# A change to a kernel

A Trainium2 kernel in raw Bass. Each change is traced through the code before it is run; then its result is given, and at the end why.

## The inputs

From the reference program:

~~~python
D_MODEL = 1024
BATCH = 1
SEQ = 256
DEPTH = 1
N_META = 16
BLOCK_Q = 128
EPS = 1e-6
MLA_HEADS = 8
MLA_Q_RANK = 256
MLA_KV_RANK = 256
MLA_NOPE_DIM = 64
MLA_ROPE_DIM = 32
MLA_V_DIM = 64
MLA_QK_DIM = MLA_NOPE_DIM + MLA_ROPE_DIM
ROPE_THETA = 10000.0
DIFF_HEADS = 4
DIFF_HEAD_DIM = 64
DIFF_V_DIM = 2 * DIFF_HEAD_DIM
DIFF_QK_WIDTH = DIFF_HEADS * 2 * DIFF_HEAD_DIM
DIFF_V_WIDTH = DIFF_HEADS * DIFF_V_DIM
NUM_BUCKETS = 32
MAX_DISTANCE = 128
_S1 = MLA_Q_RANK
_S2 = _S1 + MLA_KV_RANK
_S3 = _S2 + MLA_ROPE_DIM
_S4 = _S3 + DIFF_QK_WIDTH
_S5 = _S4 + DIFF_QK_WIDTH
IN_WIDTH = _S5 + DIFF_V_WIDTH
IN_SPLITS = (_S1, _S2, _S3, _S4, _S5)
MIX_WIDTH = MLA_HEADS * MLA_V_DIM + DIFF_V_WIDTH
PEER_HEADS = 8
PEER_N_KEYS = 128
PEER_N_EXPERTS = PEER_N_KEYS * PEER_N_KEYS
PEER_TOPK = 16
PEER_QUERY_DIM = 256
PEER_SUBKEY_DIM = PEER_QUERY_DIM // 2
PEER_CHUNK = 128
MEM_LEN = 256
HEAD_DIM = 64
CONV_CH = D_MODEL // 4
MOBA_WIDTH = D_MODEL // 2
GLA_WIDTH = D_MODEL // 4
def setup_inputs(seed=0):
    out = dict(first_inputs(seed))
    for name, value in second_inputs(seed + 1).items():
        if name != "x":
            out[name + "_2"] = value
    return out
def setup_inputs(seed=0):
    import zlib
    import numpy as np
    out = dict(_drawn_inputs(seed))
    spreads = {}
    factors = {'mla_q_norm': 5.27,
     'mla_kv_norm': 4.521,
     'mla_qk_norm_q': 5.222,
     'mla_qk_norm_k': 5.171,
     'sc_conv_b_2': 6.914,
     'gla_b_gate_2': 8.0,
     'gla_norm_g_2': 4.787,
     'norm_xattn_g_2': 8.0,
     'norm_mem_g_2': 8.0,
     'ffn_conv_b_2': 27.752,
     'norm_ffn_g_2': 8.0}
    for name, (base, spread) in spreads.items():
        noise = np.random.default_rng([zlib.crc32(name.encode()), seed]).standard_normal(out[name].shape)
        drawn = base * np.exp(spread * noise) if base else spread * noise
        out[name] = __import__('jax').numpy.asarray(drawn.astype(out[name].dtype))
    for name, factor in factors.items():
        out[name] = (out[name] * factor).astype(out[name].dtype)
    return out
~~~

## The kernel

This version passes the check below. Parts that the changes do not touch are left out, as marked.

~~~python
from contextlib import ExitStack
import math
import numpy as np
import concourse.bass as bass
from concourse import mybir
F32 = mybir.dt.float32
F32R = mybir.dt.float32r
U32 = mybir.dt.uint32
ALU = mybir.AluOpType
ACT = mybir.ActivationFunctionType
AX = mybir.AxisListType
P = 128
D = 1024
KT = D // P
NQ = 256
# ... lines 16 to 21 left out
QK, NOPE, ROPE, HEADS = 96, 64, 32, 8
DH = 4
# ... lines 24 to 27 left out
PH, NKEYS, TOPK = 8, 128, 16
EARLY = 64
SOFT_AT = 5
EARLY_G = 32
MH, GH, GDK, GDV, CHUNK = 8, 4, 32, 64, 64
# ... lines 33 to 37 left out
B_MEM = B_IN + 17
B_OUT = B_MEM + 4
B_QUERY = B_OUT + KT
B_EARLY = B_QUERY + 4 * PH
B_BESIDE = B_QUERY + 2 * PH + EARLY - EARLY_G
B_V = B_QUERY + 2 * PH + EARLY
B_PEER = B_V + EARLY
B_IN2 = B_PEER + 2 * (NKEYS - EARLY)
B_OUT2 = B_IN2 + 25
B_XQ = B_OUT2 + KT
B_XO = B_XQ + 2
B_FFN = B_XO + 2
N_BLOCKS = B_FFN + 3 * FT
assert N_BLOCKS % RING == 0
# ... lines 52 to 64 left out
def taken(n):
    return n + 1 if n < B_MEM else n + 1 - (B_OUT - B_MEM)
def lo_owner(n):
    if B_MEM <= n < B_OUT:
        return None
    return "pool" if B_QUERY <= n <= B_V or n % 2 == 0 else "dve"
class At:
    def __init__(self, first, i=0, stride=0):
        self.first, self.i, self.stride = first, i, stride
    def plus(self, k):
        return At(self.first + k, self.i, self.stride)
    def mod(self, m):
        assert self.stride % m == 0
        return self.first % m
    def div(self, m):
        assert self.stride % m == 0
        return self.value(self.first // m, self.stride // m)
    def value(self, first=None, stride=None):
        first = self.first if first is None else first
        stride = self.stride if stride is None else stride
        return first + self.i * stride if stride else first
def build(nc, dram):
    ctx = ExitStack()
    with ctx:
# ... lines 89 to 91 left out
        def sem(name):
            if name not in sems:
                sems[name] = ctx.enter_context(nc.semaphore(name))
            return sems[name]
# ... lines 96 to 102 left out
        ones = sb("ones", [P, P])
# ... lines 104 to 110 left out
        ps = ctx.enter_context(nc.psum_tensor("ps", [P, 8, 512], F32))
        cursor = [0]
        def area(*shape, rows=P):
# ... lines 114 to 116 left out
            assert cursor[0] <= NKEYS * NQ, cursor[0]
# ... lines 118 to 121 left out
        sq = area(KT * NK)
# ... lines 123 to 189 left out
        soft = area(2, PH, TOPK)
# ... lines 191 to 222 left out
        soft_hk, best_hk = rows_of(soft), rows_of(best)
        soft_flat = soft.rearrange("p a b c -> p (a b c)")
# ... lines 225 to 243 left out
        def x_k(part, k, T):
            return x_op[:, part, k * T:(k + 1) * T]
        def x_all(part, T):
            return x_op[:, part, 0:KT * T]
# ... lines 248 to 255 left out
        M_IN = 0
        M_OUT = M_IN + 17
        M_QUERY = M_OUT + KT
        M_PEER = M_QUERY + 2 * PH + EARLY
        M_IN2 = M_PEER
        M_OUT2 = M_IN2 + 25
        M_XQ = M_OUT2 + KT
        M_XO = M_XQ + 2
        M_FFN = M_XO + 2
        R_ATTN, R_MEM, R_PEER, R_MIX, R_XATTN, R_FFN, R_FINAL = range(7)
        DEFERRED = (R_XATTN, R_FFN)
# ... lines 267 to 280 left out
        U_MLA, U_DIFF, U_MOBA, U_X = (0, HEADS, HEADS + 2 * DH, HEADS + 2 * DH + MH)
        U_END = U_X + XH
# ... lines 283 to 301 left out
        def _(sp):
# ... lines 303 to 307 left out
            def next_load(n):
                if B_MEM <= n.first - RING < B_OUT:
# ... lines 310 to 315 left out
            def store(c, m):
                sp.wait_ge(sem("bank_free"), m.value())
# ... lines 318 to 322 left out
            for n in range(RING, B_EARLY + LOADS_AHEAD):
                next_load(At(n))
                w = n - LOADS_AHEAD - B_QUERY
                if w >= 0 and early(w) is not None:
# ... lines 327 to 362 left out
        def _(pool):
# ... lines 364 to 368 left out
            def los(a, b):
                for n in range(a, b):
                    if lo_owner(n) == "pool":
                        lo(At(n))
            def norm_lo(r, T):
                for k in range(1, KT, 2):
# ... lines 375 to 380 stand in the diff
                    s = scores_sb[:, u % 3, :, 0:n]
                    pool.wait_ge(sem("row_inverse"), u + 1)
                    ins = pool.tensor_tensor(s, s, row_inv[:, u % 3, :].unsqueeze(2).to_broadcast([P, 2, n]), ALU.mult)
                    if x["kind"] == "diff" and x["map"] == 1:
                        ins.then_inc(sem("map_scaled"), 1)
                        pool.wait_ge(sem("map_scaled"), x["head"] + 1)
                        ins = pool.tensor_tensor(s, s, scores_sb[:, (u - 1) % 3, :, 0:n], ALU.add)
                    ins.then_inc(sem("probs_normed"), 1)
            pool.memset(ones[:, :], 1.0).then_inc(sem("ones_set"), 1)
# ... lines 390 to 395 left out
            los(B_IN, B_IN + 1)
            norm_lo(R_ATTN, NK)
            los(B_IN + 1, B_IN + 9)
# ... lines 399 to 401 left out
            pool.tensor_tensor(rope_a[:, :, 0:NQ], q_mla,
                               con("cos", QK, cst)[:, N_META:NK].unsqueeze(1).to_broadcast([QK, HEADS, NQ]),
                               ALU.mult).then_inc(sem("rope_cos"), 1)
            los(B_IN + 9, B_MEM)
            pool.wait_ge(sem("bias_loaded"), 16 * 2 * DH)
            pool.tensor_tensor(
# ... lines 408 to 414 stand in the diff
                for j in range(RING):
                    lo(At(B_QUERY + j, i, RING))
            def even(first, end):
                first += first % 2
                rounds = (end - first) // RING
                with pool.Fori(0, rounds) as i:
                    for j in range(0, RING, 2):
                        lo(At(first + j, i, RING))
                los(first + RING * rounds, end)
            lo(At(B_V))
            even(B_V + 1, B_IN2 + 2)
# ... lines 426 to 432 stand in the diff
        def _(act):
            def hi(n):
                s = n.mod(RING)
                act.wait_ge(sem(f"raw_loaded{s}"), n.div(RING) * 16 + 16)
                if n.first >= RING:
# ... lines 438 to 445 left out
            def evacuate(n, m, dst, rows=P, T=NQ, scale=1.0):
                act.wait_ge(sem("block_used"), n + 1)
                act.activation(dst, ps[0:rows, m % 2, 0:T], ACT.Copy, scale=scale).then_inc(sem("bank_free"), 1)
            def squares(src, k, T, n=1):
                act.activation(sq[:, k * T:(k + n) * T], src, ACT.Square).then_inc(sem("rms_squares"), n)
            def root(r, T, bank=2):
                act.wait_ge(sem("rms_sum"), r + 1)
                act.activation(rt[:, 0:T], ps[:, bank, 0:T], ACT.Sqrt, scale=1.0 / D, bias=E_MODEL).then_inc(sem("rms_root"), 1)
            def norm_hi(r, T, n):
                if n:
                    act.wait_ge(sem("block_used"), n)
                for k in range(KT):
                    act.wait_ge(sem("rms_xf"), normed(r) + k + 1)
                    act.activation(x_k(0, k, T), xf[:, k * T:(k + 1) * T], ACT.Copy).then_inc(sem("rms_hi"), 1)
            def gained_hi(r, gain, tiles):
                for k in tiles:
# ... lines 462 to 487 left out
            def evacuate_in(j):
# ... lines 489 to 502 left out
                ins.then_inc(sem("bank_free"), 1)
            def lat_squares(w):
                src, n = ((proj[:, 0:2, N_META:NK], NQ), (proj[:, 2:4, :], NK))[w]
                act.wait_ge(sem("bank_free"), M_IN + 2 * w + 2)
# ... lines 507 to 517 left out
            def k_out(w):
                act.wait_ge(sem("k_product"), w + 1)
                act.activation(sq[0:NOPE, 4 * w * NK:4 * (w + 1) * NK].rearrange("p (h n) -> p h n", h=4),
# ... lines 521 to 532 left out
            act.wait_ge(sem("rms_sum"), R_MEM + 1)
# ... lines 534 to 589 left out
            def soft(u):
                n = units[u]["keys"]
                act.wait_ge(sem("max_ready"), u + 1)
                kind, h = units[u]["kind"], units[u]["head"]
                for t in range(2):
                    s = scores_sb[:, u % 3, t, 0:n]
                    src = ps[:, 2 + 2 * (u % 2) + t, 0:n] if kind == "xattn" else s
                    ins = act.activation(s, src, ACT.Exp, scale=rq[:, 0, t, h:h + 1] if kind == "mla" else 1.0,
                                         bias=row_max[:, u % 3, t:t + 1], accum_out=row_sum[:, u % 3, t:t + 1])
                ins.then_inc(sem("exp_done"), 1)
# ... lines 600 to 605 left out
            def head_out(u):
                kind, h, o = units[u]["kind"], units[u]["head"], units[u]["out"]
                act.wait_ge(sem("out_done"), o + 1)
                if kind == "diff":
                    act.activation(sq[:, h * NQ:(h + 1) * NQ], ps[:, out_bank(o), 0:NQ], ACT.Square).then_inc(sem("sub_squares"), 1)
                    dst, src = o_diff[:, h, :], ps[:, out_bank(o), 0:NQ]
                else:
# ... lines 613 to 621 stand in the diff
                    if p is not None and units[p]["out"] is not None:
                        probs_out(p)
                    if s in MEMORY_AT:
                        memory_out(MEMORY_AT.index(s))
                    if s in OUT_HI_AT:
                        his(B_OUT + OUT_HI_AT[s])
            attention(U_MLA, U_MOBA)
# ... lines 629 to 635 left out
            his(B_OUT + 4)
            for j in range(KT):
                his(B_OUT + j + 4)
                act.wait_ge(sem("bank_free"), M_OUT + j + 1)
# ... lines 640 to 643 left out
            root(R_PEER, NQ)
            norm_hi(R_PEER, NQ, B_QUERY)
            act.wait_ge(sem("mem_stored"), 16)
            def early(c, m):
                act.wait_ge(sem("block_used"), m.plus(B_QUERY - M_QUERY + 1).value())
                if c.first >= RING:
                    act.wait_ge(sem(f"early_stored{c.mod(RING)}"), c.div(RING) * 16)
                act.activation(a_out[:, c.mod(RING), :], ps[:, m.mod(2), 0:NQ], ACT.Gelu).then_inc(sem("bank_free"), 1)
            for w in range(4 * PH):
                his(B_QUERY + w + 3)
                if w % 2 == 0:
                    evacuate(B_QUERY + w, M_QUERY + w, q_peer[:, w // 2, :])
                else:
                    early(At(w // 2), At(M_QUERY + w))
            for w in range(4 * PH, B_BESIDE - B_QUERY):
                his(B_QUERY + w + 3)
                early(At(w - 2 * PH), At(M_QUERY + w))
                if w == 4 * PH + SOFT_AT:
                    act.wait_ge(sem("soft_in"), 1)
# ... lines 663 to 696 left out
            ahead[0] = B_IN2 - 1
            chunk(At(NKEYS - EARLY - 2))
            his(B_IN2)
# ... lines 700 to 708 left out
            his(B_IN2 + 2)
            residual_squares(0)
            root(R_MIX, NQ)
            norm_hi(R_MIX, NQ, B_IN2)
            def evacuate_in2(j):
                while at_in2[0] <= j:
                    k = at_in2[0]
                    his(B_IN2 + k + 3)
                    tile = IN2_ORDER[k]
                    evacuate(B_IN2 + k, M_IN2 + k, proj2[:, tile, :], scale=0.125 if 6 <= tile < 10 else 1.0)
                    at_in2[0] += 1
            at_in2 = [0]
            evacuate_in2(1)
# ... lines 722 to 727 left out
            evacuate_in2(2)
            act.wait_ge(sem("gate_step"), 2)
            act.activation(z2, z2, ACT.Ln, bias=E_ONE).then_inc(sem("gate_ln"), 1)
            evacuate_in2(3)
# ... lines 732 to 734 left out
            for n in range(NCH):
                last = csum[:, CHUNK * n + CHUNK - 1:CHUNK * n + CHUNK]
                act.activation(e_end[:, CHUNK * n:CHUNK * n + CHUNK], csum[:, CHUNK * n:CHUNK * n + CHUNK], ACT.Exp,
                               scale=-1.0, bias=last)
                ins = act.activation(decay[:, n:n + 1], last, ACT.Exp)
            ins.then_inc(sem("gla_exp"), 1)
            evacuate_in2(6)
            act.wait_ge(sem("bank_free"), M_IN2 + 7)
# ... lines 743 to 746 left out
            evacuate_in2(9)
            act.wait_ge(sem("gla_out"), 1)
            act.activation(sq[:, 0:2 * NQ].rearrange("p (a b) -> p a b", a=2), ps[:, 2:4, 0:NQ], ACT.Square
                           ).then_inc(sem("gla_squares"), 1)
            act.activation(o_gla, ps[:, 2:4, 0:NQ], ACT.Copy).then_inc(sem("gla_o"), 1)
# ... lines 752 to 762 stand in the diff
                squares(res[:, j, :], j, NQ)
            act.wait_ge(sem("block_used"), B_XQ)
            gained_hi(R_XATTN, "xattn", range(KT))
            root(R_XATTN, NQ)
            his(B_FFN + 2)
            attention(U_X, U_END)
            his(B_FFN + 2)
            act.wait_ge(sem("block_used"), B_FFN)
            for b in range(2):
                act.wait_ge(sem("bank_free"), M_XO + b + 1)
                gained_hi(R_FFN, "ffn2", range(4 * b, 4 * b + 4))
            his(B_FFN + 3)
# ... lines 775 to 779 left out
            def taps(p):
                for half, buf in enumerate((conv_a, conv_g)):
                    act.wait_ge(sem("bank_free"), p.value(M_FFN + 2 * p.first + half + 1, 2 * p.stride))
# ... lines 783 to 789 left out
            def tile(p):
                n = At(B_FFN + 3 * p.first + 3, p.i, 3 * p.stride)
# ... lines 792 to 796 left out
            his(B_FFN + 3)
# ... lines 798 to 811 left out
        def _(dve):
# ... lines 813 to 823 left out
            def los(upto):
                while ahead[0] < min(upto, N_BLOCKS):
                    if lo_owner(ahead[0]) == "dve":
                        lo(At(ahead[0]))
                    ahead[0] += 1
            def norm(r, src, gain, T, operand=True):
                dve.wait_ge(sem("rms_root"), r + 1)
                step(dve.reciprocal(rb[:, 0:T], rt[:, 0:T]))
                def lower(k):
                    dve.wait_ge(sem("rms_hi"), KT * (operands(r) - 1) + k + 1)
                    dve.tensor_tensor(x_k(1, k, T), xf[:, k * T:(k + 1) * T], x_k(0, k, T).bitcast(F32), ALU.subtract
                                      ).then_inc(sem("x_even"), 1)
                for k in range(KT):
                    dve.scalar_tensor_tensor(out=xf[:, k * T:(k + 1) * T], in0=src[:, k, :], scalar=pcol(gain, k),
                                             in1=rb[:, 0:T], op0=ALU.mult, op1=ALU.mult).then_inc(sem("rms_xf"), 1)
# ... lines 839 to 867 left out
            los(B_IN + 4)
# ... lines 869 to 884 left out
            los(B_IN + 6)
            latent_norm(1)
            los(B_IN + 8)
            dve.wait_ge(sem("bank_free"), M_IN + 5)
# ... lines 889 to 891 left out
            los(B_IN + 10)
# ... lines 893 to 897 left out
            los(B_IN + 12)
            dve.wait_ge(sem("qk_turned_read"), 1)
            dve.tensor_tensor(q_mla, q_mla, rope_a[:, :, 0:NQ], ALU.add).then_inc(sem("q_ready"), 1)
# ... lines 901 to 905 left out
            dve.tensor_tensor(rope_k, rope_k, rope_kc, ALU.add).then_inc(sem("rope_k_ready"), 1)
            los(B_IN + 14)
# ... lines 908 to 923 left out
            los(B_IN + 16)
            key_scale(1)
            los(B_MEM)
# ... lines 927 to 934 left out
            step(dve.tensor_scalar(lam[:, 7:8], lam[:, 6:7], -LAMBDA_INIT, None, ALU.add))
            dve.wait_ge(sem("q_ready"), 2)
            def soft_in(u):
                x = units[u]
                n, b = x["keys"], 2 + 2 * (u % 2)
                s = scores_sb[:, u % 3, :, 0:n]
                src = ps[:, b:b + 2, 0:n]
                dve.wait_ge(sem("scores_done"), u + 1)
                if u >= 3:
                    dve.wait_ge(sem("probs_turned"), sum(1 for v in units[:u - 2] if v["out"] is not None))
                    if units[u - 3]["out"] is None:
                        dve.wait_ge(sem("probs_normed"), u - 1)
                h, m = x["head"], row_inv[:, u % 3, :]
                if x["kind"] == "mla":
                    mask = con("mask", at=cst).rearrange("p (t k) -> p t k", t=2)
                    for t in range(2):
                        ins = dve.tensor_tensor_reduce(s[:, t], src[:, t], mask[:, t], 1.0, -3.0e38, ALU.add, ALU.max, m[:, t:t + 1])
                    ins.then_inc(sem("scores_read"), 1)
                    dve.wait_ge(sem("scores_read"), u + 1)
                    dve.scalar_tensor_tensor(out=row_max[:, u % 3, :], in0=m, scalar=-1.0, in1=rq[:, 0, :, h], op0=ALU.mult,
                                             op1=ALU.mult).then_inc(sem("max_ready"), 1)
                    return
                if x["kind"] == "diff":
                    if u == U_DIFF:
                        dve.wait_ge(sem("bias_ready"), 1)
                    for t in range(2):
                        ins = dve.scalar_tensor_tensor(out=s[:, t], in0=src[:, t], scalar=rq[:, 1, t, 2 * h + x["map"]:2 * h + x["map"] + 1],
                                                       in1=bias[:, h, t], op0=ALU.mult, op1=ALU.add)
                elif x["kind"] == "moba":
                    rel = con("rel", at=cst2).rearrange("p (t k) -> p t k", t=2)
                    ins = dve.scalar_tensor_tensor(out=s, in0=rel, scalar=2.0 ** (-8.0 * (h + 1) / MH), in1=src,
                                                   op0=ALU.mult, op1=ALU.add)
                if x["kind"] == "xattn":
                    s = src
                else:
                    ins.then_inc(sem("scores_read"), 1)
                    dve.wait_ge(sem("scores_read"), u + 1)
                step(dve.tensor_reduce(m, s, AX.X, ALU.max))
                dve.tensor_scalar(row_max[:, u % 3, :], m, -1.0, None, ALU.mult).then_inc(sem("max_ready"), 1)
# ... lines 974 to 981 left out
            def finish(u):
                x, o = units[u], units[u]["out"]
                if o is None or x["kind"] == "diff":
                    return
                rows = slice(64 * (x["head"] % 2), 64 * (x["head"] % 2) + 64)
                k = x["head"] // 2 + (2 if x["kind"] == "moba" else 0)
# ... lines 988 to 997 stand in the diff
                    if p is not None:
                        inverse(p)
                    before = o
                    if s == OUT_LO_AT:
                        los(B_OUT + 1)
                finish(before)
            attention(U_MLA, U_MOBA)
# ... lines 1005 to 1018 left out
            def add_residual(n, m, dst, src):
                dve.wait_ge(sem("block_used"), n + 1)
                dve.tensor_tensor(dst, ps[:, m % 2, 0:NQ], src, ALU.add).then_inc(sem("bank_free"), 1)
            for k in range(KT):
                los(min(B_OUT + k + 3, B_QUERY))
                add_residual(B_OUT + k, M_OUT + k, res[:, k, :], h_t[:, k, N_META:NK])
            dve.wait_ge(sem("bank_free"), M_QUERY)
            norm(R_PEER, res, "ffn", NQ)
# ... lines 1027 to 1039 left out
            for j in range(2 * PH):
# ... lines 1041 to 1043 left out
                if j % 2:
                    h = j // 2
                    dve.wait_ge(sem("key_scores_read"), j + 1)
                    for t in range(2):
                        ins = dve.tensor_tensor(cand[:, t, :].rearrange("p (a b) -> p a b", a=TOPK),
                                                top_v[:, t, j - 1, :].unsqueeze(2).to_broadcast([P, TOPK, TOPK]),
                                                top_v[:, t, j, :].unsqueeze(1).to_broadcast([P, TOPK, TOPK]), ALU.add)
# ... lines 1051 to 1053 left out
            dve.tensor_tensor(soft_hk, best_hk, best_hk[:, :, 0:1].to_broadcast([P, 2 * PH, TOPK]), ALU.subtract
                              ).then_inc(sem("soft_in"), 1)
# ... lines 1056 to 1060 left out
            for half in range(2):
                for t in range(2):
# ... lines 1063 to 1067 left out
                    ins = dve.tensor_reduce(expert[:, half, t].rearrange("p a b -> p (a b)"), hits, AX.X, ALU.add)
                    step(ins)
            dve.wait_ge(sem("soft_exp"), 1)
            step(dve.tensor_reduce(soft_s.rearrange("p a b -> p (a b)"), soft_hk, AX.X, ALU.add))
# ... lines 1072 to 1113 left out
            los(B_V + 2)
            dve.wait_ge(sem("bank_free"), M_PEER)
# ... lines 1116 to 1122 left out
            los(B_PEER + 3)
# ... lines 1124 to 1130 left out
            ahead[0] = B_IN2 - 1
            chunk(At(NKEYS - EARLY - 2))
            los(B_IN2)
            chunk(At(NKEYS - EARLY - 1))
            def add_sum(r):
                for b in range(4):
                    if b < 3:
                        dve.wait_ge(sem("sum_ready"), 3 * r + b + 1)
                    else:
                        dve.wait_ge(sem("block_used"), (B_IN2, N_BLOCKS)[r])
                    two = flat2(res[:, 2 * b:2 * b + 2, :])
                    dve.tensor_tensor(two, ps[:, 4 + b, :], two, ALU.add).then_inc(sem("res_ready"), 1)
            los(B_IN2 + 2)
            add_sum(0)
            norm(R_MIX, res, "mix", NQ)
            los(B_IN2 + 5)
# ... lines 1147 to 1150 left out
            for n in range(NCH):
                c = slice(CHUNK * n, CHUNK * n + CHUNK)
                ins = dve.tensor_tensor_scan(csum[:, c], ones[:, 0:CHUNK], log_a[:, c], 0.0, ALU.mult, ALU.add)
            ins.then_inc(sem("csum_ready"), 1)
            los(B_IN2 + 6)
            dve.wait_ge(sem("gla_exp"), 2)
            dve.wait_ge(sem("bank_free"), M_IN2 + 3)
# ... lines 1158 to 1162 left out
            los(B_IN2 + 9)
# ... lines 1164 to 1169 left out
            for n in range(NCH - 1):
                dve.wait_ge(sem("gla_update"), n + 1)
                step(dve.tensor_tensor(upd[:, n, :], ps[:, 2 + n % 2, 0:256], con("gblk", at=cst2), ALU.mult))
                ins = dve.scalar_tensor_tensor(out=state[:, n + 1, :], in0=state[:, n, :], scalar=decay[:, n:n + 1],
                                               in1=upd[:, n, :], op0=ALU.mult, op1=ALU.add)
                ins.then_inc(sem("gla_state"), 1)
                dve.wait_ge(sem("gla_state"), n + 1)
                los(B_IN2 + 10 + n)
            los(B_IN2 + 13)
# ... lines 1179 to 1181 left out
            los(B_IN2 + 15)
# ... lines 1183 to 1189 left out
            los(B_IN2 + 20)
            dve.wait_ge(sem("bank_free"), M_IN2 + 17)
            step(dve.tensor_tensor(flat2(conv_u), flat2(proj2[:, 2:4, :]), flat2(proj2[:, 4:6, :]), ALU.mult))
            for t in range(2):
                w = [pcol("scw", 3 * t + j) for j in range(3)]
                step(dve.tensor_scalar(conv_y[:, t, :], conv_u[:, t, :], w[2], pcol("scb", t), ALU.mult, ALU.add))
                for back in (1, 2):
                    step(dve.scalar_tensor_tensor(out=conv_y[:, t, back:NQ], in0=conv_u[:, t, 0:NQ - back], scalar=w[2 - back],
# ... lines 1198 to 1209 stand in the diff
            dve.wait_ge(sem("bank_free"), M_XQ)
            gained_lo(R_XATTN, "xattn")
            los(B_XQ + 2)
            inverse_root(R_XATTN)
            for j in range(2):
                dve.wait_ge(sem("block_used"), B_XQ + j + 1)
                dve.scalar_tensor_tensor(out=q_x[:, j, :], in0=ps[:, (M_XQ + j) % 2, 0:NQ], scalar=0.125, in1=rb[:, 0:NQ],
                                         op0=ALU.mult, op1=ALU.mult).then_inc(sem("bank_free"), 1)
                los(B_XQ + j + 3)
            attention(U_X, U_END)
            for b in range(2):
                dve.wait_ge(sem("block_used"), B_XO + b + 1)
                four = flat2(res[:, 4 * b:4 * b + 4, :])
                dve.tensor_tensor(four, banks(2 * b, 2), four, ALU.add).then_inc(sem("bank_free"), 1)
            los(B_FFN + 2)
            dve.wait_ge(sem("bank_free"), M_FFN)
            gained_lo(R_FFN, "ffn2")
            inverse_root(R_FFN)
            def scale(p, half):
                done = B_FFN + 1 + half if p.first == 0 else B_FFN + 3 * p.first + half
                dve.wait_ge(sem("block_used"), p.value(done, 3 * p.stride))
                dve.tensor_tensor(up_out[:, half, p.mod(2), :], ps[:, half, 0:NQ], rb[:, 0:NQ], ALU.mult
                                  ).then_inc(sem("bank_free"), 1)
            def conv(p):
                for half, buf in enumerate((conv_a, conv_g)):
                    dve.wait_ge(sem("tap_done"), p.value(2 * p.first + half + 1, 2 * p.stride))
                    for back, done in ((1, "conv_step"), (2, "conv_done")):
                        a = PARAMS["cw"][0] + 3 * half + 2 - back
                        dve.scalar_tensor_tensor(out=buf[:, p.mod(2), back:NQ], in0=up_out[:, half, p.mod(2), 0:NQ - back],
                                                 scalar=par[:, bass.ds(p.value(a + 6 * p.first, 6 * p.stride), 1)],
                                                 in1=buf[:, p.mod(2), back:NQ], op0=ALU.mult, op1=ALU.add
# ... lines 1241 to 1243 left out
            def gate(p):
# ... lines 1245 to 1249 left out
                if p.first >= 2:
                    dve.wait_ge(sem("block_used"), p.value(B_FFN + 3 * (p.first - 2) + 5, 3 * p.stride))
# ... lines 1252 to 1255 left out
            def tile(p):
                n = At(B_FFN + 3 * p.first + 3, p.i, 3 * p.stride)
# ... lines 1258 to 1267 left out
            los(B_FFN + 3)
# ... lines 1269 to 1275 left out
            gate(At(FT - 1))
            add_sum(1)
            norm(R_FINAL, res, "final", NQ, operand=False)
        @block.tensor
        def _(pe):
            def parts(s, wa, wb, k_hi, k_lo):
# ... lines 1282 to 1288 stand in the diff
                        pe.wait_ge(*free)
                for k in tiles:
# ... lines 1291 to 1298 stand in the diff
            def projections(n, m, count, T=NQ, ready=None):
                for j in range(count):
                    project(At(n + j), (m + j) % 2, T, bank_free(m + j), ready if j == 0 else None)
            def norm_sum(r, k, T, bank=2):
                pe.wait_ge(sem("rms_squares"), KT * r + k + 1)
                mm = pe.matmul(ps[:, bank, 0:T], ones[:, :], sq[:, k * T:(k + 1) * T], start=(k == 0), stop=(k == KT - 1))
                if k == KT - 1:
                    mm.then_inc(sem("rms_sum"), 1)
            def norm(r, T, bank=2):
                for k in range(KT):
# ... lines 1309 to 1326 stand in the diff
                    mm = pe.matmul(ps[0:rows, b + a // 512, 0:e - a], stationary, src[:, a:e], start=True, stop=True)
                return mm
            pe.wait_ge(sem("ones_set"), 1)
            norm(R_ATTN, NK)
            def project_in(j):
                projections(B_IN + j, M_IN + j, 1, NK, operand(R_ATTN) if j == 0 else None)
# ... lines 1333 to 1338 left out
            def latent_sum(w):
                n = (NQ, NK)[w]
                pe.wait_ge(sem("lat_squares"), w + 1)
                for k in range(2):
                    a = w * 2 * NQ + k * n
                    mm = pe.matmul(ps[:, 2 + w, 0:n], ones[:, :], lat_sq[:, a:a + n], start=(k == 0), stop=(k == 1))
# ... lines 1345 to 1408 left out
            pe.matmul(ps[0:8, 3, 0:NK], ones[NOPE:QK, 0:8], rope_sq, start=True, stop=False)
            for h in range(HEADS):
                mm = pe.matmul(ps[0:8, 3, 0:NK], one_in[0:NOPE, 7 - h:15 - h], sq[0:NOPE, h * NK:(h + 1) * NK],
# ... lines 1412 to 1415 left out
            pe.wait_ge(sem("bank_free"), M_IN + 9)
            for t in range(2):
                for h in range(HEADS):
                    a = h * NQ + P * t
                    pe.matmul(ps[:, 2, 8 * t + h:8 * t + h + 1], xf[0:QK, a:a + P], ones[0:QK, 0:1], start=True, stop=True)
# ... lines 1421 to 1429 left out
            pe.wait_ge(sem("bank_free"), M_IN + 13)
# ... lines 1431 to 1444 left out
            pe.matmul(ps[:, 2, 0:2], ones[0:64, :], lam[0:64, 0:2], start=True, stop=True).then_inc(sem("lam_sum"), 1)
            project_in(16)
            pe.wait_ge(sem("bank_free"), M_OUT)
# ... lines 1448 to 1458 left out
            def memory(j):
                if j < 4:
                    n = B_MEM + j
                    pe.wait_ge(sem(f"raw_loaded{n % RING}"), 16 * (n // RING) + 16)
                    pe.wait_ge(sem("rms_xf"), KT * (R_MEM + 1))
                    if j and j < 3:
                        pe.wait_ge(sem("memory_out"), j)
                    for k in range(KT):
                        mm = pe.matmul(ps[:, memory_bank(j), 0:NQ], raw[:, n % RING, k * P:k * P + P], mem_t[:, k, :],
                                       start=(k == 0), stop=(k == KT - 1))
                    mm.then_inc(sem("block_used"), 1)
                else:
                    pe.wait_ge(sem("memory_out"), 4)
                    for t in range(2):
                        for f in range(2):
                            a = (2 * t + f) * P
                            mm = pe.transpose(ps[:, memory_bank(j), a:a + P], v_mem_t[:, f, t * P:t * P + P], ident)
                    mm.then_inc(sem("v_mem_turned"), 1)
            def scores(u):
                x = units[u]
                h, n, b = x["head"], x["keys"], 2 + 2 * (u % 2)
                if u >= 2:
                    pe.wait_ge(sem("exp_done" if units[u - 2]["kind"] == "xattn" else "scores_read"), u - 1)
                for t in range(2):
                    c = slice(P * t, P * t + P)
                    half = slice(64 * (h % 2), 64 * (h % 2) + 64)
                    if x["kind"] == "mla":
                        q, k = q_mla[:, h, c], k_mla[:, h, :]
                    elif x["kind"] == "diff":
                        half = slice(64 * x["map"], 64 * x["map"] + 64)
                        q, k = dqn[half, h, c], dkn[half, h, :]
                    elif x["kind"] == "moba":
                        q, k = proj2[half, 6 + h // 2, c], proj2[half, 10 + h // 2, :]
                    else:
                        q, k = q_x[half, h // 2, c], kv_x[half, h // 2, :]
                    mm = pe.matmul(ps[:, b + t, 0:n], q, k, start=True, stop=True)
                mm.then_inc(sem("scores_done"), 1)
# ... lines 1496 to 1498 left out
            def turn(u):
                o, n = units[u]["out"], units[u]["keys"]
                if o is None:
# ... lines 1502 to 1513 left out
            def weigh(u):
                x = units[u]
                o, h, n = x["out"], x["head"], x["keys"]
                if o is None:
# ... lines 1518 to 1522 left out
                tiles = 3 if n > NQ else 2
                for t in range(tiles):
# ... lines 1525 to 1532 left out
                        v = kv_x[0:k, 2 + t, 64 * h:64 * h + 64]
                    mm = pe.matmul(ps[rows, out_bank(o), 0:NQ], v, probs_t[0:k, o % 2, t, :], start=(t == 0), stop=(t == tiles - 1))
                mm.then_inc(sem("out_done"), 1)
            def sub_sum(h):
                pe.wait_ge(sem("sub_squares"), h + 1)
                mm = pe.matmul(ps[0:8, 0, 0:NQ], pair_in[:, 6 - 2 * h:14 - 2 * h], sq[:, h * NQ:(h + 1) * NQ],
# ... lines 1539 to 1549 stand in the diff
                            sub_sum(units[o]["head"] - 1)
                    if p is not None:
                        turn(p)
                    if s in MEMORY_AT:
                        memory(MEMORY_AT.index(s))
            attention(U_MLA, U_MOBA)
            sub_sum(DH - 1)
            memory(3)
            pe.wait_ge(sem("sub_inverse"), 1)
            for h in range(DH):
                pe.matmul(ps[:, 2 + h, 0:NQ], map_of[:, P * h:P * h + P], sub_r, start=True, stop=True).then_inc(sem("sub_spread"), 1)
# ... lines 1561 to 1567 stand in the diff
                if j >= 2:
                    pe.wait_ge(sem("key_scores_read"), j - 1)
                for t in range(2):
                    mm = pe.matmul(ps[:, 2 + j % 2, NKEYS * t:NKEYS * (t + 1)], q_peer[:, j, P * t:P * t + P], sub_keys[:, j, :],
                                   start=True, stop=True)
                mm.then_inc(sem("key_scores"), 1)
            for j in range(2 * PH):
                for w in range(2 * j, 2 * j + 2):
                    projections(B_QUERY + w, M_QUERY + w, 1, NQ, operand(R_PEER) if w == 0 else None)
                key_scores(j)
            projections(B_EARLY, M_QUERY + 4 * PH, B_BESIDE - B_EARLY)
            pe.wait_ge(sem("route_ready"), 1)
            for w in range(3):
                for t in range(2):
                    src = (expert[:, w, t] if w < 2 else soft[:, t]).rearrange("p a b -> p (a b)")
# ... lines 1583 to 1585 left out
            def beside(i, first=False):
                for j in range(RING):
                    m = At(M_PEER - EARLY_G + j, i, RING)
                    project(At(B_BESIDE + j, i, RING), m.mod(2), NQ, (sem("bank_free"), m.plus(-1).value()))
# ... lines 1590 to 1600 left out
            def expand(n, b, first, last):
                s = n.mod(RING)
                for k in range(KT):
                    out = ps[:, 4 + k // 2, (k % 2) * NQ:(k % 2 + 1) * NQ]
                    for j, (w, x) in enumerate(parts(s, P * k, P * k + P, h_op[:, b, 0, :], h_op[:, b, 1, :])):
                        mm = pe.matmul(out, w, x, start=(first and j == 0 and k % 2 == 0), stop=(last and j == 2),
                                       skip_group_check=True)
                    if last and k % 2 and k < KT - 1:
# ... lines 1609 to 1615 left out
            def chunk(d):
                n = At(B_PEER + 1 + 2 * d.first, d.i, 2 * d.stride)
                project(n, (d.first + 1) % 2, NQ, (sem("gelu_done"), d.value()) if d.first else None)
# ... lines 1619 to 1626 left out
            pe.wait_ge(sem("bank_free"), M_PEER)
            project(At(B_PEER), 0, NQ)
# ... lines 1629 to 1634 left out
            arrived(At(B_IN2 - 1))
            pe.wait_ge(sem("acts_ready"), NKEYS)
            expand(At(B_IN2 - 1), (NKEYS - 1) % 2, False, True)
            norm(R_MIX, NQ)
            def project_in2(j, count=1):
                projections(B_IN2 + j, M_IN2 + j, count, NQ, operand(R_MIX) if j == 0 else None)
            project_in2(0, 2)
            pe.wait_ge(sem("bank_free"), M_IN2 + 1)
            pe.wait_ge(sem("cst2_loaded"), 32)
            pe.matmul(ps[:, 2, 0:NQ], w_gate, proj2[0:16, 24, :], start=True, stop=True).then_inc(sem("gate_product"), 1)
            project_in2(2, 5)
            pe.wait_ge(sem("gate_z"), 1)
            pe.wait_ge(sem("bank_free"), M_IN2 + 5)
# ... lines 1648 to 1654 left out
            project_in2(7)
# ... lines 1656 to 1668 left out
            project_in2(8)
            pe.wait_ge(sem("gla_state"), 1)
            state_update(2)
            project_in2(9)
# ... lines 1673 to 1684 left out
            project_in2(10)
            pe.wait_ge(sem("gla_squares"), 1)
            spread(4, con("blk64", at=cst2), sq, 2 * NQ).then_inc(sem("gla_sum"), 1)
            project_in2(11)
            pe.wait_ge(sem("bank_free"), M_IN2 + 11)
            for t in range(2):
# ... lines 1691 to 1705 stand in the diff
            attention(U_X, U_END)
            pe.wait_ge(sem("y_ready"), HEADS + DH + MH + XH)
            for b in range(2):
                n = At(B_XO + b)
                arrived(n)
# ... lines 1711 to 1717 left out
            def up(p, n):
                for half in range(2):
                    free = (sem("bank_free"), p.value(M_FFN + 2 * p.first - 1 + half, 2 * p.stride)) if p.first else None
                    project(n.plus(half), half, NQ, free, operand(R_FFN) if p.first == 0 and half == 0 else None)
                    if p.first == 0 and half == 0:
                        norm(R_FFN, NQ, 4)
            def down(p, n, last=False):
                arrived(n)
                pe.wait_ge(sem("acts_ready"), p.value(NKEYS + p.first + 1))
                expand(n, p.mod(2), p.first == 0, last)
            def tile(p):
                n = At(B_FFN + 2 + 3 * p.first, p.i, 3 * p.stride)
                up(p.plus(1), n)
                down(p, n.plus(2))
            up(At(0), At(B_FFN))
# ... lines 1733 to 1736 left out
            down(At(FT - 1), At(N_BLOCKS - 1), last=True)
            norm(R_FINAL, NQ)
def constants():
# ... lines 1740 to 1743 left out
    put("blk64", np.kron(np.eye(2), np.ones((64, 64))))
    put("iota", np.tile(np.arange(P), (P, 1)))
    half = ROPE // 2
# ... lines 1747 to 1753 left out
    cos, sin = np.ones((QK, NK)), np.zeros((QK, NK))
    for j in range(2):
        cos[NOPE + half * j:NOPE + half * (j + 1)] = np.cos(angle).T
        sin[NOPE + half * j:NOPE + half * (j + 1)] = np.sin(angle).T
# ... lines 1758 to 1774 left out
def layout(a):
    def lay(name):
        return np.asarray(a[name], np.float32)
    def tiles(w):
# ... lines 1779 to 1783 left out
    def feature_major(x):
        return np.ascontiguousarray(x.T.reshape(KT, P, -1).transpose(1, 0, 2).reshape(P, -1))
# ... lines 1786 to 1791 left out
    up_a, up_g = (tiles(pad(up[:, FF * j:FF * (j + 1)], D, FT * P)) for j in range(2))
    down = pad(lay("ffn_w_down_2")[0], FT * P, D).reshape(FT, P, D)
    wo = lay("xattn_wo_2")[0].reshape(2, P, 2, 4, P).transpose(2, 1, 3, 0, 4).reshape(2, P, D)
    query = tiles(lay("peer_w_query")[0])
# ... lines 1796 to 1800 left out
    for group in (tiles(np.concatenate([w_in[:, :512], rope, w_in[:, 544:]], axis=1)), tiles(lay("xattn_wkv_2")[0]),
                  tiles(lay("w_out")[0]), early, peer, tiles(pad(lay("w_in_2")[0], D, 25 * P))[IN2_ORDER],
                  tiles(lay("w_out_2")[0]), tiles(lay("xattn_wq_2")[0]), wo, ffn):
# ... lines 1804 to 1806 left out
    assert at == N_BLOCKS
    params = np.zeros((P, N_PARAMS), np.float32)
    def put(name, v, k=0, twice=False):
# ... lines 1810 to 1813 left out
        params[:, PARAMS[name][0] + k:PARAMS[name][0] + k + n] = cols.reshape(n, P).T
# ... lines 1815 to 1828 left out
    for half in range(2):
# ... lines 1830 to 1857 left out
~~~

## The check

Each version is built for the chip and then run in the instruction-level simulator with its race detector on. The run must end, and the outputs must be finite and agree with the reference within bounds. A version can fail by a data race, a semaphore race, a deadlock, NaN or inf, wrong values, a read of memory that it has not written, or a refusal by the build. The simulator fills memory that was never written with NaN and refuses most reads of bytes that still belong to an earlier tile.

## Change 1, to the kernel above

~~~diff
--- before.py
+++ after.py
@@ -375,6 +375,17 @@
                     pool.wait_ge(sem("rms_hi"), KT * (operands(r) - 1) + k + 1)
                     pool.tensor_tensor(x_k(1, k, T), xf[:, k * T:(k + 1) * T], x_k(0, k, T).bitcast(F32), ALU.subtract
                                        ).then_inc(sem("x_odd"), 1)
+            def add_squares(r, n):
+                for k in range(1, KT - 1):
+                    los(pool_at[0], n + k + 3)
+                    pool_at[0] = max(pool_at[0], n + k + 3)
+                    pool.wait_ge(sem("rms_squares"), KT * r + k + 1)
+                    if squares_added[0]:
+                        pool.wait_ge(sem("squares_added"), squares_added[0])
+                    pool.tensor_tensor(sq[:, 0:NQ], sq[:, 0:NQ], sq[:, k * NQ:(k + 1) * NQ], ALU.add
+                                       ).then_inc(sem("squares_added"), 1)
+                    squares_added[0] += 1
+            pool_at, squares_added = [0], [0]
             def normalise(a, b):
                 for u in range(a, b):
                     x, n = units[u], units[u]["keys"]
@@ -408,7 +419,9 @@
                 bias, bias, con("mask", at=cst).rearrange("p (t k) -> p t k", t=2).unsqueeze(1).to_broadcast([P, DH, 2, NK]),
                 ALU.add).then_inc(sem("bias_ready"), 1)
             normalise(U_MLA, U_MOBA)
-            los(B_OUT, B_QUERY + 2)
+            pool_at[0] = B_OUT
+            add_squares(R_PEER, B_OUT)
+            los(pool_at[0], B_QUERY + 2)
             norm_lo(R_PEER, NQ)
             los(B_QUERY + 2, B_QUERY + RING)
             with pool.Fori(1, (B_V - B_QUERY) // RING) as i:
@@ -426,7 +439,9 @@
             norm_lo(R_MIX, NQ)
             even(B_IN2 + 2, B_OUT2 + 2)
             normalise(U_MOBA, U_X)
-            los(B_OUT2 + 2, B_FFN + 2)
+            pool_at[0] = B_OUT2 + 2
+            add_squares(R_XATTN, B_OUT2)
+            los(pool_at[0], B_FFN + 2)
             normalise(U_X, U_END)
             even(B_FFN + 2, N_BLOCKS)
         @block.scalar
@@ -613,9 +628,9 @@
                     rows = slice(64 * (h % 2), 64 * (h % 2) + 64)
                     dst, src = x_k(0, h // 2 + (2 if kind == "moba" else 0), NQ)[rows], ps[rows, out_bank(o), 0:NQ]
                 act.activation(dst, src, ACT.Copy).then_inc(sem("y_hi"), 1)
-            def attention(a, b):
+            def attention(a, b, begun=False):
                 for s, p, o in walk(a, b):
-                    if s is not None:
+                    if s is not None and not (begun and s == a):
                         soft(s)
                     if o is not None and units[o]["out"] is not None:
                         head_out(o)
@@ -752,11 +767,13 @@
             evacuate_in2(10)
             act.wait_ge(sem("gla_sum"), 1)
             act.activation(acc_sb[:, 0:512], ps[:, 4, :], ACT.Sqrt, scale=1.0 / GDV, bias=E_MODEL).then_inc(sem("gla_root"), 1)
+            evacuate_in2(22)
+            soft(U_MOBA)
             evacuate_in2(24)
             act.wait_ge(sem("mix_ready"), 2)
             act.activation(x_op[:, 0, 0:2 * NQ], flat2(conv_y), ACT.Copy).then_inc(sem("mix_hi"), 1)
             act.activation(x_op[:, 0, 6 * NQ:8 * NQ], flat2(y_gla), ACT.Copy).then_inc(sem("mix_hi"), 1)
-            attention(U_MOBA, U_X)
+            attention(U_MOBA, U_X, True)
             for j in range(KT):
                 his(B_OUT2 + j + 3)
                 act.wait_ge(sem("bank_free"), M_OUT2 + j + 1)
@@ -988,10 +1005,10 @@
                 dve.wait_ge(sem("y_hi"), o + 1)
                 dve.tensor_tensor(x_k(1, k, NQ)[rows], ps[rows, out_bank(o), 0:NQ], x_k(0, k, NQ)[rows].bitcast(F32),
                                   ALU.subtract).then_inc(sem("y_ready"), 1)
-            def attention(a, b):
+            def attention(a, b, begun=False):
                 before = None
                 for s, p, o in walk(a, b):
-                    if s is not None:
+                    if s is not None and not (begun and s == a):
                         soft_in(s)
                     if before is not None:
                         finish(before)
@@ -1198,12 +1215,14 @@
                                                   in1=conv_y[:, t, back:NQ], op0=ALU.mult, op1=ALU.add))
                 los(B_IN2 + 22 + t)
             dve.tensor_tensor(flat2(conv_y), flat2(conv_y), flat2(proj2[:, 0:2, :]), ALU.mult).then_inc(sem("mix_ready"), 1)
+            los(B_IN2 + 25)
+            soft_in(U_MOBA)
             los(B_OUT2 + 2)
             for w, (src, a) in enumerate(((conv_y, 0), (y_gla, 6))):
                 dve.wait_ge(sem("mix_hi"), w + 1)
                 dve.tensor_tensor(x_op[:, 1, a * NQ:(a + 2) * NQ], flat2(src), x_op[:, 0, a * NQ:(a + 2) * NQ].bitcast(F32),
                                   ALU.subtract).then_inc(sem("mix_lo"), 1)
-            attention(U_MOBA, U_X)
+            attention(U_MOBA, U_X, True)
             for k in range(KT):
                 los(B_OUT2 + k + 3)
                 add_residual(B_OUT2 + k, M_OUT2 + k, res[:, k, :], res[:, k, :])
@@ -1282,7 +1301,7 @@
                 return ((w_hi[:, s, wa:wb], k_hi), (w_hi[:, s, wa:wb], k_lo), (w_lo[:, s, wa:wb], k_hi))
             def arrived(n):
                 pe.wait_ge(*rest_taken(n))
-            def project(n, m_bank, T=NQ, free=None, ready=None, tiles=range(KT)):
+            def project(n, m_bank, T=NQ, free=None, ready=None, tiles=range(KT), last=KT - 1):
                 if 0 in tiles:
                     arrived(n)
                     if free is not None:
@@ -1291,8 +1310,8 @@
                     if ready is not None and ready(k) is not None:
                         pe.wait_ge(*ready(k))
                     for j, (w, x) in enumerate(parts(n.mod(RING), k * P, k * P + P, x_k(0, k, T), x_k(1, k, T))):
-                        mm = pe.matmul(ps[:, m_bank, 0:T], w, x, start=(k == 0 and j == 0), stop=(k == KT - 1 and j == 2))
-                if KT - 1 in tiles:
+                        mm = pe.matmul(ps[:, m_bank, 0:T], w, x, start=(k == 0 and j == 0), stop=(k == last and j == 2))
+                if last in tiles:
                     mm.then_inc(sem("block_used"), 1)
             def bank_free(m):
                 return (sem("bank_free"), m - 1) if m >= 2 else None
@@ -1309,18 +1328,13 @@
                     norm_sum(r, k, T, bank)
             def operand(r):
                 return lambda k: (sem("x_odd" if k % 2 else "x_even"), KT // 2 * (operands(r) - 1) + k // 2 + 1)
-            def mixed(n, m, r, ready):
-                if ready is not None:
-                    for half in (range(KT // 2), range(KT // 2, KT)):
-                        for k in range(2):
-                            project(At(n + k), (m + k) % 2, NQ, (sem("bank_free"), M_OUT), ready if k == 0 else None, half)
-                    norm_sum(r, 0, NQ)
-                    memory(4)
-                for k in range(2 if ready is not None else 0, KT):
-                    projections(n + k, m + k, 1)
-                    if k:
-                        norm_sum(r, k - 1, NQ)
-                norm_sum(r, KT - 1, NQ)
+            def mixed(n, m, r, begun):
+                projections(n + begun, m + begun, KT - begun)
+                pe.wait_ge(sem("squares_added"), KT - 2 if r == R_PEER else 2 * (KT - 2))
+                pe.matmul(ps[:, 2, 0:NQ], ones[:, :], sq[:, 0:NQ], start=True, stop=False)
+                pe.wait_ge(sem("rms_squares"), KT * (r + 1))
+                pe.matmul(ps[:, 2, 0:NQ], ones[:, :], sq[:, (KT - 1) * NQ:KT * NQ], start=False, stop=True
+                          ).then_inc(sem("rms_sum"), 1)
             def spread(b, stationary, src, n, rows=P):
                 for a in range(0, n, 512):
                     e = min(n, a + 512)
@@ -1539,11 +1553,14 @@
                                start=(h == 0), stop=(h == DH - 1))
                 if h == DH - 1:
                     mm.then_inc(sem("sub_sum"), 1)
-            def attention(a, b):
-                scores(a)
+            def attention(a, b, begun=False, fill=None):
+                if not begun:
+                    scores(a)
                 for s, p, o in walk(a, b):
                     if s is not None and s + 1 < b:
                         scores(s + 1)
+                    if s is None and fill is not None:
+                        fill(0 if p is not None else 1)
                     if o is not None:
                         weigh(o)
                         if units[o]["kind"] == "diff" and units[o]["out"] is not None and units[o]["head"]:
@@ -1561,7 +1578,11 @@
             def heads_out(k):
                 return (sem("y_ready"), 2 * k + 2 if k < HEADS // 2 else HEADS // 2 + k + 1)
             pe.wait_ge(sem("y_ready"), HEADS)
-            mixed(B_OUT, M_OUT, R_PEER, heads_out)
+            for half in (range(KT // 2), range(KT // 2, KT)):
+                for j in range(2):
+                    project(At(B_OUT + j), (M_OUT + j) % 2, NQ, (sem("bank_free"), M_OUT), heads_out if j == 0 else None, half)
+            memory(4)
+            mixed(B_OUT, M_OUT, R_PEER, 2)
             def key_scores(j):
                 pe.wait_ge(sem("sub_keys_loaded"), 16)
                 pe.wait_ge(sem("bank_free"), M_QUERY + 2 * j + 1)
@@ -1691,15 +1712,22 @@
                 for f in range(4):
                     mm = pe.transpose(ps[:, 6 + t, f * P:f * P + P], proj2[:, 14 + f, P * t:P * t + P], ident)
                 mm.then_inc(sem("mv_turned"), 1)
-            project_in2(12, 13)
-            pe.wait_ge(sem("bank_free"), M_OUT2)
+            project_in2(12, 11)
             pe.wait_ge(sem("gla_o"), 1)
             pe.wait_ge(sem("gla_root"), 1)
+            pe.wait_ge(sem("bank_free"), M_IN2 + 19)
+            scores(U_MOBA)
+            project_in2(23, 2)
+            pe.wait_ge(sem("bank_free"), M_OUT2)
             pe.wait_ge(sem("mv_ready"), 2)
-            attention(U_MOBA, U_X)
-            pe.wait_ge(sem("mix_lo"), 2)
+            def first_out2(part):
+                pe.wait_ge(sem("mix_lo"), part + 1)
+                project(At(B_OUT2), M_OUT2 % 2, tiles=(range(0, 2), range(6, 8))[part], last=None)
+            assert M_OUT2 % 2 == 0
+            attention(U_MOBA, U_X, True, first_out2)
             pe.wait_ge(sem("y_ready"), HEADS + DH + MH)
-            mixed(B_OUT2, M_OUT2, R_XATTN, None)
+            project(At(B_OUT2), M_OUT2 % 2, tiles=range(2, 6), last=5)
+            mixed(B_OUT2, M_OUT2, R_XATTN, 1)
             projections(B_XQ, M_XQ, 2, NQ, operand(R_XATTN))
             pe.wait_ge(sem("bank_free"), M_XO)
             pe.wait_ge(sem("kv_back"), 16)
~~~

### Trace

1. The hunks, in diff order.
 - Pool gains `add_squares`: `sq` tile 0, `rms_squares`, new `squares_added`. It is called for R_PEER and R_XATTN, with `los` split around it.
 - ACT `attention` gains `begun`; `evacuate_in2(22)` and `soft(U_MOBA)` move ahead.
 - DVE gets the same flag, with `los(B_IN2 + 25)` and `soft_in(U_MOBA)` ahead of `mix_hi`.
 - PE `project` gains `last`; `mixed` is rewritten (bank 2, `rms_sum`).
 - PE `attention` gains `begun` and `fill`.
 - B_OUT's first two blocks and `memory(4)` move to the caller.
 - `scores(U_MOBA)` goes between IN2 blocks 22 and 23; `first_out2` fills bank 0 in parts.

2. Is the sum of squares complete and ordered? The pool runs k = 1..6. At k=1 in R_PEER it waits `rms_squares` for 16+2 = 18, so ACT has finished tiles 0 and 1. At k=4 it waits 21 and `squares_added` 3. At k=6 it waits 23 and 5. PE waits `squares_added` 6, multiplies tile 0 with start, then waits `rms_squares` 24 and multiplies tile 7 with stop. All eight tiles enter once. For R_XATTN the first pool wait is 32+2 = 34 with `squares_added` 6, and PE waits 12. Only the pool increments the new semaphore. The seventh increment needs R_XATTN squares, far behind PE's wait for 6.

3. Read-after-write on the pool: the Trainium skill (GPSIMD Engine Reference) says consecutive pool instructions are no barrier between cores. Each add waits for the previous add's semaphore, except the very first, whose inputs come from ACT. All operands are SBUF, so the engine may access them. Later ACT writes to `sq` follow `root`, which waits `rms_sum`; that comes after both PE reads and all pool reads.

4. Can the pool starve PE of low parts? Before waiting for square k the pool has issued lows to n+k+2. Square k needs only block k. For k=1 lows reach B_OUT+3; for k=4, B_OUT+6; for k=6, B_OUT+8 = B_QUERY. The high part for k+2 comes from ACT at j=k-1 for B_OUT (`his(B_OUT + j + 4)`) and at j=k for B_OUT2 (`+3`), in each case before ACT waits for residual j. ACT does not wait for the square additions there. Afterwards `los(B_OUT+9, B_QUERY+2)` and `los(B_OUT2+9, B_FFN+2)` continue without repeats or gaps. No cycle appears.

5. `mixed` for R_PEER: begun=2 starts at block n+2, bank (m+2)%2, with wait `bank_free` m+1, so residual 0 has been read. Each of the first two blocks increments `block_used` once, in the second half. Removed with `norm_sum(r, 0)` is a wait for square 0 before `memory(4)`. That sum was open in bank 2 and block 1 was live, so the memory bank likely lies elsewhere. `memory(4)` keeps its wait `memory_out` 4, and `heads_out` for k=7 has waited `y_ready` 12, which covers the head outputs. The `memory_bank` body is left out.

6. Bank 2 in `mixed`: its earlier users are the head spreads or scores, finished through `y_ready`. The group starts once and stops once. The PSUM page of the Trainium skill says the first matmul clears the whole bank's bits; no other group is open in that bank. This closes.

7. `scores(U_MOBA)`: u=16, banks 2 and 3, `scores_read` 15 for unit 14. ACT's reads of banks 2:4 close through `gla_o`; its read of bank 4 closes through `gla_root`. Banks 6 and 7 are read for `mv_ready`, which is waited before `attention` resumes. No bank conflict follows.

8. Are its operands evacuated? Head 0 reads `proj2` tiles 6 and 10. Project 22 already waits `bank_free` M_IN2+21, so indices 0..20 of IN2_ORDER are in SBUF; the explicit M_IN2+19 adds nothing beyond that. Waits elsewhere show tile 24 first, tiles 14..17 within 11, and conv tiles 0..5 within 17, while eight q/k tiles plausibly fill 17..24. If 6 and 10 stand at 17 and 18, +19 is the exact need. If the order were 6,7,...,13, tile 10 would be index 21 and its write would race with the read. IN2_ORDER is left out, so this remains the main uncertainty; the constant 19 = 17+2 fits an interleaved q/k order.

9. Moved first unit. PE issues block 22, then the scores. ACT evacuates through 22 with highs to B_IN2+24, then `soft` waits `max_ready` 17. DVE issues lows through B_IN2+24, then waits `scores_done` 17, which needs neither block 23 nor 24. PE block 23 needs index 21 evacuated, block 24 needs 22: both precede ACT's soft wait. DVE publishes `max_ready`, ACT evacuates 23 and 24, and only then overwrites `x_op` with `mix_hi`, so PE is done reading it. DVE follows with `mix_lo`. The flag skips s == a once on each of the three engines, so counts match. Whether `scores_sb` overlays y_gla or conv_y lies in left-out lines.

10. `first_out2`: with `walk` yielding (None, p, o) and then (None, None, o), part 0 runs tiles 0,1 and part 1 tiles 6,7. Tile 0 starts bank 0; `last=None` gives neither stop nor increment. Tiles 2..5 follow after `y_ready`, stop at 5, and increment once. Tiles 0,1,6,7,2..5 are each used once. Bank 0 was freed by `bank_free` M_OUT2, and B_OUT2's low is issued by DVE or pool before the mix step. `mixed` with begun=1 next uses bank 1, waiting M_OUT2. The `walk` body is left out, but both values of `fill` match a three-stage pipeline.

11. Weighing: counts, banks and progress hold on the printed lines. The riskiest new access is the early read of `proj2` tiles 6 and 10, closed by the `bank_free` wait M_IN2+19 (in effect +21) if the q/k order is interleaved. The rival is a data race there. The forecast is a pass, with moderate confidence.

Verdict before the run: it passes the check (chance of passing: 64 in 100).

### Result

The version passed the check.

## Why change 1 passed

A near version deadlocked:

~~~text
DeadlockException: Deadlock detected!
simulate(): machine quiescent with 11 timeline(s) still parked — deadlock:
  Core 0: DVE waits for ACT, ACT waits for DVE.
  The program has branches, so an instruction said to be still to come may never run.
  Core 0: DVE is stuck at I-3636 (TensorTensor, kernel.py:838): hi_done (Sem124) is 322 and must be >= 324. ACT I-1916 (Activation, kernel.py:454) would add 1, but comes 3 instructions after I-1912, where ACT is stuck; 29 more instructions would add to it.
[cut]
~~~

From that version to this one:

~~~diff
--- before.py
+++ after.py
@@ -378,6 +378,6 @@
             def add_squares(r, n):
                 for k in range(1, KT - 1):
-                    los(pool_at[0], n + k + 4)
-                    pool_at[0] = max(pool_at[0], n + k + 4)
+                    los(pool_at[0], n + k + 3)
+                    pool_at[0] = max(pool_at[0], n + k + 3)
                     pool.wait_ge(sem("rms_squares"), KT * r + k + 1)
                     if squares_added[0]:
@@ -1216,6 +1216,7 @@
                 los(B_IN2 + 22 + t)
             dve.tensor_tensor(flat2(conv_y), flat2(conv_y), flat2(proj2[:, 0:2, :]), ALU.mult).then_inc(sem("mix_ready"), 1)
+            los(B_IN2 + 25)
+            soft_in(U_MOBA)
             los(B_OUT2 + 2)
-            soft_in(U_MOBA)
             for w, (src, a) in enumerate(((conv_y, 0), (y_gla, 6))):
                 dve.wait_ge(sem("mix_hi"), w + 1)
~~~

The tightest place is the first MoBA unit, pulled ahead of the last two input blocks. ACT runs `evacuate_in2(22)`, whose `his(B_IN2 + k + 3)` stops below B_OUT2, then sits in `soft(U_MOBA)` on `max_ready` 17. The highs of B_OUT2 and B_OUT2 + 1 come only in `evacuate_in2(24)`, after it. So before `soft_in(U_MOBA)` DVE may ask for no high past B_IN2 + 24. `los(B_IN2 + 25)` keeps to that; `los(B_OUT2 + 2)` follows the unit.

The near version ran `los(B_OUT2 + 2)` first. With B_IN at 0 (its line is left out), B_OUT2 is 326, and `taken` gives 322 for B_IN2 + 24 and 324 for B_OUT2 + 1, which is odd and so DVE's. The message prints exactly `hi_done` 322 against 324. ACT's stuck instruction I-1912 is likely the wait in `soft`: DVE owes `max_ready`, ACT owes the highs. The order of the calls in the code decides it: each engine runs its own instruction stream in order, so neither engine can go past its wait to what the other one needs.

PE closes its part too: blocks 23 and 24 need evacuations through 21 and 22, both before ACT's `soft`.

The near version's Pool reach of `n + k + 4` also differs. The message does not blame it; that reach alone is not run.

On a chip. No chip run of this version is shown, and a pass in the simulator leaves that open.

The trace in hindsight. The forecast was right. Step 9 decided it: highs to B_IN2+24, lows through B_IN2+24, then `scores_done` 17, with no dependence on blocks 23 and 24. Step 8 rested on the left-out IN2_ORDER and step 9 on the layout of `scores_sb`; the pass shows no race on either in the simulator. Step 5 inferred the left-out memory bank and step 10 the left-out `walk`; the run found no conflict or missing tile there.

To carry over. When one unit of a pipeline is hoisted on several in-order engines, list how far each shared producer (here ACT's highs) has run before its new wait, and check that the engine it waits for asks for nothing beyond that first.
